# A change to a kernel

A Trainium2 kernel in Tile. Each change is traced through the code before it is run; then its result is given, and at the end why.

## The inputs

From the reference program:

~~~python
D_MODEL = 1024
BATCH = 1
SEQ = 256
DEPTH = 2
GRID_W = 64
CTX_LEN = 256
N_MIXERS = 4
Q_BLOCK = 128
ROPE_BASE = 10000.0
EPS = 1e-6
ADA_CHUNKS = 6
RET_HEADS = 4
RET_DK = D_MODEL // RET_HEADS
RET_DV = 2 * RET_DK
RET_CHUNK = 128
DIFF_HEADS = 8
DIFF_DH = D_MODEL // (2 * DIFF_HEADS)
DIFF_DV = 2 * DIFF_DH
NA_HEADS = 16
NA_DH = D_MODEL // NA_HEADS
NA_WIN_H = 8
NA_WIN_W = 16
MLA_HEADS = 16
MLA_Q_RANK = 256
MLA_KV_RANK = 128
MLA_NOPE = 64
MLA_ROPE = 32
MLA_V = 64
MLA_QK = MLA_NOPE + MLA_ROPE
FFN_HIDDEN = -(-8 * D_MODEL // (3 * 256)) * 256
HEAD_DIM = 64
ROT_DIM = HEAD_DIM // 4
ROPE_THETA = 500000.0
A_Q_HEADS = 8
A_KV_HEADS = 2
A_WINDOW = 128
B_GROUPS = ((128, 1), (512, 4), (2048, 16))
N_B_GROUPS = 3
B_HEADS_PER_GROUP = 4
D_FF = 4 * D_MODEL
PLE_DIM = 256
N_BRANCHES = 2
LN_EPS = 1e-5
DEEPNORM_ALPHA = (2 * DEPTH) ** 0.25
DEEPNORM_BETA = (8 * DEPTH) ** -0.25
A_Q_W = A_Q_HEADS * HEAD_DIM
A_KV_W = A_KV_HEADS * HEAD_DIM
B_W = B_HEADS * HEAD_DIM
def setup_inputs(seed=0):
    out = dict(first_inputs(seed))
    for name, value in second_inputs(seed + 1).items():
        if name != "x":
            out[name + "_2"] = value
    return out
def setup_inputs(seed=0):
    import zlib
    import numpy as np
    out = dict(_drawn_inputs(seed))
    spreads = {}
    factors = {'ret_norm_g': 8.0,
     'diff_q_norm_g': 8.0,
     'diff_k_norm_g': 8.0,
     'diff_lambda': 8.0,
     'diff_subln_g': 28.014,
     'b_gate_2': 8.0,
     'a_sink_2': 59.026,
     'w_branch_a_2': 3.319,
     'w_branch_b_2': 4.367,
     'b_ple_gate_2': 5.841}
    for name, (base, spread) in spreads.items():
        noise = np.random.default_rng([zlib.crc32(name.encode()), seed]).standard_normal(out[name].shape)
        drawn = base * np.exp(spread * noise) if base else spread * noise
        out[name] = __import__('jax').numpy.asarray(drawn.astype(out[name].dtype))
    for name, factor in factors.items():
        out[name] = (out[name] * factor).astype(out[name].dtype)
    return out
~~~

## The kernel

This version passes the check below. Parts that the changes do not touch are left out, as marked.

~~~python
import math
from contextlib import ExitStack
import concourse.bass as bass
import concourse.tile as tile
from concourse import bass_isa, mybir
from concourse._compat import with_exitstack
F32 = mybir.dt.float32
F32R = mybir.dt.float32r
BF16 = mybir.dt.bfloat16
AF = mybir.ActivationFunctionType
OP = mybir.AluOpType
AX = mybir.AxisListType
# ... lines 13 to 16 left out
ALPHA = 4.0 ** 0.25
# ... lines 18 to 24 left out
def tile_blocks(ctx: ExitStack, tc: tile.TileContext, a, out, stop=None):
# ... lines 26 to 39 left out
    def t2(dt=F32):
        return tp.tile([128, 512], dt, tag="t2", name="t2", bufs=4)
# ... lines 42 to 56 left out
        pe.matmul(ps, lh, rl, start=start, stop=False)
        pe.matmul(ps, lh, rh, start=False, stop=False)
        pe.matmul(ps, ll, rh, start=False, stop=stop)
    mhalf = st.tile([128, 8], F32, name="mhalf")
    pool.memset(mhalf, -0.5)
    act.activation(tiny(8), mhalf, AF.Tanh)
# ... lines 63 to 93 left out
    def rsqrt(src, n, scale, eps):
        v = tiny(8)[:, :n]
        dve.tensor_scalar(v, src, scale, eps, op0=OP.mult, op1=OP.add)
# ... lines 97 to 99 left out
    def split(src, hi, lo):
        return act.activation(hi, src, AF.Copy), dve.tensor_sub(lo, src, f(hi))
    def raw_units(src, kc, n):
        step = 1024 // n
        for k0 in range(0, kc, step):
            kk = min(step, kc - k0)
            r = wp.tile([128, 1024], F32, tag="raw", name="raw", bufs=3)[:, :kk * n]
            piece = src[:, k0:k0 + kk]
# ... lines 108 to 113 left out
            yield k0, kk, r
# ... lines 115 to 117 left out
    def step(after=None):
# ... lines 119 to 144 left out
    def units(src, kc, n):
        for k0, kk, r in raw_units(src, kc, n):
# ... lines 147 to 152 left out
            yield k0, kk, hv, lv
    def rows_view(w):
        return w.rearrange("(k p) n -> p k n", p=128)
    def proj_tok(src, kc, tiles, n=512, t_outer=0):
        ps = [acc(cols=n) for _ in tiles]
        held = []
        for k0, kk, h, l in units(src, kc, n):
            held.append((k0, kk, h, l))
            if k0 + kk < kc and k0 + kk > kc - t_outer:
                continue
            for p, (x, t0) in zip(ps, tiles):
                for j0, jj, hh, ll in held:
                    for k in range(jj):
                        kg_ = j0 + k
                        mm3(p, x.hi(kg_, t0, t0 + 128), x.lo(kg_, t0, t0 + 128), hh[:, k], ll[:, k],
                            kg_ == 0, kg_ == kc - 1)
            held = []
            yield None
        yield ps
    def run(g):
        r = None
        for r in g:
            pass
        return r
    def proj_feat(src, kc, n, x, t0, t1):
        ps = [acc(cols=t1 - t0) for _ in range(n // 128)]
        for k0, kk, h, l in units(src, kc, n):
            for i, p in enumerate(ps):
                for k in range(kk):
                    kg_ = k0 + k
                    w = slice(i * 128, (i + 1) * 128)
# ... lines 184 to 186 left out
    def rms_rows(xt):
        junk = t2().bitcast(BF16)
# ... lines 189 to 192 left out
        dve.tensor_scalar(ss[:, 2:3], ss[:, 0:1], 1.0 / D, RMS_EPS, op0=OP.mult, op1=OP.add)
        dve.scalar_tensor_tensor(ss[:, 2:3], ss[:, 1:2], 1.0 / D, ss[:, 2:3], op0=OP.mult, op1=OP.add)
# ... lines 195 to 198 left out
        act.activation(xn[1], xt[:, 512:1024], AF.Copy, scale=r)
# ... lines 200 to 207 left out
    def ln_rows(xt):
        mean, r = ln_stats(xt)
        nb = tiny(1)
        dve.scalar_tensor_tensor(nb, mean, -1.0, r, op0=OP.mult, op1=OP.mult)
        x0, x1 = xt[:, 0:512], xt[:, 512:1024]
        act.activation(x1, x1, AF.Identity, scale=r, bias=nb)
# ... lines 214 to 216 left out
        ps = tr()
# ... lines 218 to 222 left out
    def affine(src, c, hi, lo, sc, sh):
        v = t2().rearrange("p (c t) -> p c t", c=2)
        act.activation(v[:, 0], src[:, 0], AF.Identity, scale=sc(c), bias=sh(c))
        dve.tensor_scalar(v[:, 1], src[:, 1], sc(c + 1), sh(c + 1), op0=OP.mult, op1=OP.add)
        split(v, hi, lo)
    def feat_tile(xn, t, x, sc=None, sh=None):
        for k in (0, 4):
# ... lines 230 to 233 left out
            if sc:
                src, v = v, t2().rearrange("p (c t) -> p c t", c=4)
                for i in range(4):
                    if i % 2:
                        dve.tensor_scalar(v[:, i], src[:, i], sc(k + i), sh(k + i), op0=OP.mult, op1=OP.add)
                    else:
                        act.activation(v[:, i], src[:, i], AF.Identity, scale=sc(k + i), bias=sh(k + i))
            last = split(v, x.quad(k, t * 128, True), x.quad(k, t * 128, False))
        return last
    def proj_last(src, kc, tiles, epi, feat, lag=-6):
        ps = [[acc(), acc()] for _ in tiles] if len(tiles) == 2 else None
        assert ps or kc == 4
        def cols(k0, k1, n):
            return units(src[:, k0:k1, n * 512:(n + 1) * 512], k1 - k0, 512)
        for u in range(0, kc - 4, 2):
            for n in range(2):
                for _, kk, h, l in cols(u, u + 2, n):
                    for p, (x, t0) in zip(ps, tiles):
# ... lines 252 to 257 left out
        for t, (x, t0) in enumerate(tiles):
# ... lines 259 to 264 left out
            if t:
                last = feat(t - 1) if t < 3 else (feat(t - 1), last)[1]
            epi(t, p)
        if len(tiles) == 4:
# ... lines 269 to 276 left out
    def split_scaled(src, col, hi, lo):
        act.activation(hi, src, AF.Copy, scale=col)
        dve.scalar_tensor_tensor(lo, src, col, f(hi), op0=OP.mult, op1=OP.subtract)
# ... lines 280 to 290 left out
    act.activation(tc_, cT, AF.Tanh, scale=0.5)
    sT = st.tile([128, 16], F32, name="sT")
    dve.scalar_tensor_tensor(sT, tc_, 1.0, cT, op0=OP.add, op1=OP.mult)
# ... lines 294 to 306 left out
    def ada_first(q, w):
        for c in range(2):
# ... lines 309 to 314 left out
            s = t2()[0:2, 0:256]
            act.activation(s, ps, AF.Copy)
# ... lines 317 to 319 left out
            dve.scalar_tensor_tensor(mods[0][:, c, q * 2:q * 2 + 2], pt, float(c),
                                     adab[:, 0, c, q * 2:q * 2 + 2].unsqueeze(2).to_broadcast([128, 2, 2]),
                                     op0=OP.add, op1=OP.add)
    def ada_cols(l, c, n, streams, gates=None, scratch=None):
        ac = [tp.tile([128, 512], F32, tag="ad", name="ad", bufs=2) for _ in streams]
        lo, cs = c * D + n * 512, slice(n * 512, (n + 1) * 512)
# ... lines 326 to 328 left out
        for k in range(8):
            r = wp.tile([128, 512], F32, tag="rb", name="rb", bufs=2)
            nc.sync.dma_start(r, a["ada_w"][l, k * 128:(k + 1) * 128, lo:lo + 512])
            for s in streams:
# ... lines 333 to 335 left out
                else:
                    dve.scalar_tensor_tensor(ac[s], r, w, ac[s], op0=OP.mult, op1=OP.add)
            if k < 7:
                yield
        for s in streams:
            for h in range(2):
                cs = slice(n * 512 + h * 256, n * 512 + h * 256 + 256)
                rt = tp.tile([128, 256], F32, tag="ar", name="ar", bufs=1)
                pool.partition_all_reduce(rt, ac[s][:, h * 256:h * 256 + 256], 128, bass_isa.ReduceOp.add)
# ... lines 345 to 348 left out
                else:
# ... lines 350 to 352 left out
                    dve.tensor_reduce(m, rv, AX.X, OP.add)
                    j = n * 4 + h * 2
                    dve.scalar_tensor_tensor(mods[l][:, c, j:j + 2, s], m, 1.0 if c in (1, 4) else 0.0,
                                             adab[:, l, c, j:j + 2], op0=OP.add, op1=OP.add)
        yield
    def mod_fns(l, c, s):
        return (lambda k: mods[l][:, c + 1, k, s:s + 1]), (lambda k: mods[l][:, c, k, s:s + 1])
    def modulator(l, c, xs, acts):
        norm = {}
        def epi(t):
            norm[t] = rms_rows(xs[t])
        def feat(t):
            x, col, s = acts(t)
            return feat_tile(norm[t], col, x, *mod_fns(l, c, s))
        return epi, feat
    def gated(xt, ps, gate, n):
        cs = slice(n * 512, (n + 1) * 512)
        t = t2()
# ... lines 371 to 383 left out
    for s, xt in enumerate((x_lat, x_ctx)):
        xn = [rms_rows(t) for t in xt]
        v = slot(f"A{s}", F32).rearrange("p (c t) -> p c t", t=256)
        for k in range(0, 8, 2):
# ... lines 388 to 390 left out
            else:
                act.activation(v[:, k:k + 2], ps, AF.Copy)
# ... lines 393 to 398 left out
    dve.tensor_scalar(lg_d, lg_e, 2.0, None, op0=OP.add)
# ... lines 400 to 406 left out
    for n in (17, 15, 13, 11, 9, 7, 5, 3, 1):
        dve.tensor_tensor(lg_p, lg_p, lg_q, op=OP.mult)
        dve.tensor_scalar(lg_p, lg_p, 1.0 / n, None, op0=OP.add)
# ... lines 410 to 412 left out
    dve.scalar_tensor_tensor(log_gamma, lg_p, -2.0, log_gamma, op0=OP.mult, op1=OP.add)
# ... lines 414 to 429 left out
    def ret_decay(h):
# ... lines 431 to 433 left out
        u, v = t2(), t2()
        act.activation(u, cb1, AF.Exp, scale=lf, bias=lg256[:, h:h + 1])
        act.activation(v, cb1, AF.Exp, scale=lg_neg[:, 4 + h:5 + h], bias=lg256[:, 4 + h:5 + h])
        dve.tensor_tensor(dt[:, :, 0:256], v2(u), v2(v), op=OP.add)
        u, v = t2(), t2()
# ... lines 439 to 446 left out
    def ret_qk(g, qk, qkl):
        ps = run(g)
        for t in range(4):
            if t < 2:
                s, v = t2(), t2()
# ... lines 452 to 460 left out
            else:
                s = t2()
                act.activation(s, ps[t], AF.Copy)
            tk = slice(t * 128, (t + 1) * 128)
            to_feat(s, qk[:, :, tk], qkl[:, :, tk])
    def ret_in(h, g=None):
        qk, qkl = slot("A0"), slot("A1")
        qkv, qklv = [t.rearrange("p (c t) -> p c t", t=512) for t in (qk, qkl)]
        ret_qk(g or proj_tok(ret_qk_src(h), 8, tok4), qkv, qklv)
        vh, vl = [slot(t).rearrange("p (t d) -> p t d", t=4) for t in ("A2", "A3")]
        ps = run(proj_tok(wr[:, :, 2048 + h * 512:2560 + h * 512], 8, tok4))
# ... lines 472 to 474 left out
    def ret_scores(qk, qkl, dt):
        loc = slot("P4").rearrange("p (l j i) -> p l j i", l=2, j=2)
        cro = slot("P8").rearrange("p (l j i) -> p l j i", l=2, j=2)
        for c in range(2):
            for j in range(2):
# ... lines 480 to 482 left out
                kt = slice(c * 256 + j * 128, c * 256 + j * 128 + 128)
# ... lines 484 to 489 left out
    def ret_gate(h):
        sg = slot("A6", F32).rearrange("p (c t) -> p c t", c=4)
        ps = proj_feat(wr[:, :, 4096 + h * 512:4608 + h * 512], 8, 512, h0, 0, 512)
        for c in range(4):
            th = t2()
            act.activation(th, ps[c], AF.Tanh, scale=0.5)
            dve.scalar_tensor_tensor(th, th, 1.0, ps[c], op0=OP.add, op1=OP.mult)
            act.activation(sg[:, c], th, AF.Copy, scale=ret_gh[:, h * 4 + c:h * 4 + c + 1])
        return sg
    def ret_av(loc, cro, vh, vl, sg, place):
        z, zl = [slot(p) for p in place]
        zv, zlv = [t.rearrange("p (c t) -> p c t", c=4) for t in (z, zl)]
        def post(t, ps):
# ... lines 503 to 508 left out
            nb = tiny(1)
            dve.scalar_tensor_tensor(nb, mv[:, 0:1], -1.0, r, op0=OP.mult, op1=OP.mult)
            act.activation(on, ps, AF.Identity, scale=r, bias=nb)
# ... lines 512 to 514 left out
            tk = slice(t * 128, (t + 1) * 128)
# ... lines 516 to 532 left out
    def ret_out(h, z, gates):
        xs = x_lat + x_ctx
        for n in range(2):
            src = wro[:, h * 4:h * 4 + 4, n * 512:(n + 1) * 512]
            ps = run(proj_tok(src, 4, [(z, t * 128) for t in range(4)]))
            for t in range(4):
                gated(xs[t], ps[t], gates[t // 2], n)
    first = proj_tok(ret_qk_src(0), 8, tok4)
# ... lines 541 to 571 left out
    epi, feat = modulator(0, 3, x_all, lambda t: (h1, t, t // 2))
    def gated_all(xs, gates, epi):
        def f_(t, ps):
            for n in range(2):
                gated(xs[t], ps[n], gates[t // 2], n)
            epi(t)
        return f_
    proj_last(wro[:, 12:16], 4, [(pend, t * 128) for t in range(4)], gated_all(x_all, gates, epi), feat)
    feat(3)
    def done(name, xs):
        if stop != name:
            return False
        for t, x in enumerate(xs):
# ... lines 585 to 588 left out
    lamv = t2()[:, 0:256]
    pool.dma_start(lamv, a["lam"].partition_broadcast(128))
    ropeD = t2()[:, 0:256]
    pool.dma_start(ropeD, a["diff_cst"])
    ropeD_c, ropeD_s = [ropeD[:, i * 128:(i + 1) * 128].rearrange("p (t d) -> p t d", t=2) for i in range(2)]
    prod = t2()[:, 0:128].rearrange("p (a d) -> p a d", a=2)
# ... lines 595 to 597 left out
    dve.tensor_reduce(lsum, prod, AX.X, OP.add)
# ... lines 599 to 602 left out
    dve.tensor_scalar(nlam, nlam, -LAMBDA_INIT, None, op0=OP.add)
    sub_gain = st.tile([128, 1], F32, name="sub_gain")
    dve.tensor_scalar(sub_gain, sub_col, 1.0 - LAMBDA_INIT, None, op0=OP.mult)
    def gain_tables(g, scale, tabs):
        gs = t2()[:, 0:64]
        dve.tensor_scalar(gs, g, scale, None, op0=OP.mult)
# ... lines 609 to 619 left out
    def swiglu(l, x, ntok, cols, places, xs, gates, first_split, ends):
# ... lines 621 to 623 left out
        for part, (c0, c1) in enumerate(cols):
            hid = [None] * (c1 - c0)
            for c in range(c0, c1, 2):
# ... lines 627 to 636 left out
                for p, q in spans:
                    ps = [[acc(cols=q - p) for _ in range(2)] for _ in range(2)]
                    for g in range(2):
                        for k0, kk, h, lo in held[g]:
                            for s in range(2):
                                w = slice(s * 128, s * 128 + 128)
# ... lines 643 to 645 left out
                    for s in range(2):
                        i = (c - c0) % per + s
                        u = t2()[:, 0:q - p]
                        act.activation(u, ps[0][s], AF.Tanh, scale=0.5)
                        dve.scalar_tensor_tensor(u, u, 1.0, ps[0][s], op0=OP.add, op1=OP.mult)
# ... lines 651 to 654 left out
            tiles = [(hx, t * 128) for t in range(nt)]
            last = part == len(cols) - 1
            if not last or nt > 2:
                c1_ = c1 - 4 if last else c1
                for n in range(2):
                    ps = run(proj_tok(w2[:, c0:c1_, n * 512:(n + 1) * 512], c1_ - c0, tiles))
                    for t in range(nt):
                        gated(xs[t], ps[t], gates[t // 2], n)
            if last:
                if nt > 2:
                    k_ = c1 - c0 - 4
                    hx = Act(lambda k, p, q, hx=hx: hx.hi(k + k_, p, q), lambda k, p, q, hx=hx: hx.lo(k + k_, p, q))
                    tiles, c0 = [(hx, t * 128) for t in range(nt)], c1 - 4
                epi, feat = ends()
                proj_last(w2[:, c0:c1], c1 - c0, tiles, gated_all(xs, gates, epi), feat, -14)
                return feat
    gates = [slot("G0", F32), slot("G1", F32)]
    scratch = dr.tile([1, D], F32, name="gate_row")
    background("gate", 1, [ada_cols(0, 5, n, (0, 1), gates) for n in range(2)])
    background("mods", 1.6, [ada_cols(1, c, n, (0, 1)) for c in (0, 1) for n in range(2)])
    background("mods", 2.2, [ada_cols(1, 2, n, (0,), scratch=scratch) for n in range(2)])
    background("mods2", 2.2, [ada_cols(1, c, n, (0,)) for c in (3, 4) for n in range(2)])
    hl1, hc1 = [None] * 2
    def l1_in():
        nonlocal hl1, hc1
        require("mods")
        hl1, hc1 = act256(slot("H0"), slot("H1")), act256(slot("H2"), slot("H3"))
        return modulator(1, 0, x_all, lambda t: ((hl1, hc1)[t // 2], t % 2, t // 2))
    feat = swiglu(0, h1, 512, [(0, 12), (12, 22)], [("A0", "A1"), ("A2", "A3"), ("A4", "A5")], x_all, gates, 1, l1_in)
    if done("L0", x_all):
        return
    feat(3)
    wd = rows_view(a["diff_w_in"][0])
    tok2 = [(hl1, 0), (hl1, 128)]
    tokd = tok2 + [(hc1, 0), (hc1, 128)]
    def head_norm(ps, tab, t):
        u, v = t2(), t2()
        g3 = lambda x: x.rearrange("p (h d) -> p h d", h=8)
        act.activation(u, ps, AF.Square)
        ss = tiny(8)
        dve.tensor_reduce(ss, g3(u), AX.X, OP.add)
        r = rsqrt(ss, 8, 1.0 / 64, RMS_EPS)
        dve.tensor_tensor(g3(v), g3(ps), r.unsqueeze(2).to_broadcast([128, 8, 64]), op=OP.mult)
        if t is None:
            return v
        w = t2()
        v5, w5 = [x.rearrange("p (h r q d) -> p h r q d", h=8, r=2, q=2) for x in (v, w)]
        s5 = tab[:, 1, t].rearrange("p (r q d) -> p r q d", r=2, q=2)
        for q in range(2):
            for r in range(2):
                dve.tensor_tensor(w5[:, :, r, q], v5[:, :, r, 1 - q],
                                  s5[:, r, q].unsqueeze(1).to_broadcast([128, 8, 16]), op=OP.mult)
        dve.tensor_tensor(g3(u), g3(v), tab[:, 0, t].unsqueeze(1).to_broadcast([128, 8, 64]), op=OP.mult)
        dve.tensor_add(u, u, w)
        return u
    qh, ql = [slot(t).rearrange("p (h t) -> p h t", h=8) for t in ("A0", "A1")]
    def proj_pairs(src, groups):
        held = []
        for tiles in groups:
            ps = [acc() for _ in tiles]
            for i in range(4):
                if len(held) == i:
                    held.append(next(ws) if i else next(ws := units(src, 8, 512)))
                k0, kk, h, l = held[i]
                for p, (x, t0) in zip(ps, tiles):
                    for k in range(k0, k0 + kk):
# ... lines 721 to 726 stand in the diff
            yield
        for t in range(2):
            tk = slice(t * 128, (t + 1) * 128)
            to_feat(head_norm(ps[t], qtab, t), qh[:, n * 4:n * 4 + 4, tk], ql[:, n * 4:n * 4 + 4, tk], ps[t])
    def diff_k(n, places):
        kv[n, 0] = [slot(t).rearrange("p (h t) -> p h t", h=4) for t in places]
        ctx = 0
        for ps in proj_pairs(wd[:, :, 1024 + n * 512:1536 + n * 512], lat_ctx):
            if ps:
                for t in range(2):
                    tk = slice(ctx * 256 + t * 128, ctx * 256 + t * 128 + 128)
                    s = head_norm(ps[t], ktab, None if ctx else t)
                    to_feat(s, kv[n, 0][0][:, :, tk], kv[n, 0][1][:, :, tk], ps[t], kg_col if ctx else None)
                ctx = 1
            yield
    def diff_v(n, places):
        vh, vl = [slot(t).rearrange("p (t d) -> p t d", t=4) for t in places]
        ctx = 0
        for ps in proj_pairs(wd[:, :, 2048 + n * 512:2560 + n * 512], lat_ctx):
            if ps:
                for t in range(2):
                    split(ps[t], vh[:, ctx * 2 + t], vl[:, ctx * 2 + t])
                ctx = 1
            yield
        kv[n, 1] = [vh, vl]
    kv = {}
    sums = st.tile([128, 2, 16], F32, name="sums")
    def diff_attend():
        exps, pts, ons = {}, {}, {}
        def col(m, j, t):
            i = (j // 2) * 4 + t * 2 + j % 2
            return sums[:, m, i:i + 1]
        def score(j, t):
            kh, kl = kv[j // 4, 0]
            tk = slice(t * 128, t * 128 + 128)
            exps[j, t] = []
            for m in range(2):
                ps = sc()
                pr = slice(m * 64, m * 64 + 64)
                mm3(ps, qh[pr, j, tk], ql[pr, j, tk], kh[pr, j % 4], kl[pr, j % 4], True, True)
                nm = tiny(1)
                dve.tensor_reduce(nm, ps, AX.X, OP.max, negate=True)
                ex = ta()
                act.activation(ex, ps, AF.Exp, bias=nm, accum_out=col(m, j, t))
                exps[j, t].append(ex)
        def combine(j, t):
            if t == 0:
                pts[j] = [slot(g)[:, 0:1024].rearrange("p (c t) -> p c t", c=4) for g in (("P4", "C0"), ("X2", "X3"))[j % 2]]
            e0, e1 = exps.pop((j, t))
            w = tiny(2)
            dve.reciprocal(w[:, 0:1], col(1, j, t))
            dve.scalar_tensor_tensor(w[:, 1:2], col(0, j, t), nlam, w[:, 0:1], op0=OP.mult, op1=OP.mult)
            dve.scalar_tensor_tensor(e0, e1, w[:, 1:2], e0, op0=OP.mult, op1=OP.add)
            to_feat(e0, *[p[:, :, t * 128:t * 128 + 128] for p in pts[j]])
        def values(j):
            vh, vl = kv[j // 4, 1]
            pt = pts.pop(j)
            ps = tr(cols=256)
            dv = slice((j % 4) * 128, (j % 4) * 128 + 128)
            for c in range(4):
                mm3(ps, vh[:, c, dv], vl[:, c, dv], pt[0][:, c], pt[1][:, c], c == 0, c == 3)
            if j % 2 == 0:
                ons[0] = wp.tile([128, 512], F32, tag="rb", name="rb", bufs=2)
            act.activation(ons[0][:, (j % 2) * 256:(j % 2) * 256 + 256], ps, AF.Copy)
        def pair(p):
# ... lines 792 to 801 left out
            dve.tensor_reduce(sq, g4(u), AX.X, OP.add)
# ... lines 803 to 813 left out
        for u in range(20):
# ... lines 815 to 827 left out
            yield
    def weave(main, other, every=1):
        r, i = None, 0
        for r in main:
            i += 1
            if i % every == 0:
                next(other, None)
        return r
    def alongside(main, other, before):
        for i, _ in enumerate(main, 1):
            for _ in range(before.count(i)):
                next(other, None)
    o_ = []
    od = Act(lambda k, p, q: o_[k // 2][0][:, k % 2, p:q], lambda k, p, q: o_[k // 2][1][:, k % 2, p:q])
    wdo = rows_view(a["diff_w_out"][0])
    def diff_out():
        ps = [[acc() for _ in range(2)] for _ in range(2)]
        held = []
        for p in range(4):
            for n in range(2):
                for k0, kk, h, l in units(wdo[:, p * 2:p * 2 + 2, n * 512:(n + 1) * 512], 2, 512):
                    held.append((n, p * 2, kk, h, l))
                if p < 3:
                    for t in range(2):
                        out_mm(ps, t, held)
                    held = []
                    yield
        for t in range(2):
            out_mm(ps, t, held)
            if t:
                feat(0)
            epi(t, ps[t])
        yield
    def out_mm(ps, t, held):
        tk = (t * 128, t * 128 + 128)
        for n, k0, kk, h, l in held:
            for k in range(kk):
                mm3(ps[t][n], od.hi(k0 + k, *tk), od.lo(k0 + k, *tk), h[:, k], l[:, k], k0 + k == 0, k0 + k == 7)
    streams = {"q": diff_q(0), "Q": diff_q(1), "k": diff_k(0, ("A2", "A3")), "v": diff_v(0, ("A4", "A5")),
               "K": diff_k(1, ("A6", "P8")), "V": diff_v(1, ("A2", "A3")), "a": diff_attend(), "o": diff_out()}
    def emit(order):
        for c in order:
            next(streams[c], None)
    emit('qqqqqqvvvvvvvvvvvkkkkkkkkkk')
    gates = [slot("G0", F32)]
    act.dma_start(gates[0], scratch[0].partition_broadcast(128))
    for n in range(2):
        ns = slice(n * 512, (n + 1) * 512)
        b = t2()
        act.dma_start(b, a["ada_b"][1, 2 * D + n * 512:2 * D + n * 512 + 512].partition_broadcast(128))
        dve.tensor_add(gates[0][:, ns], gates[0][:, ns], b)
    emit('QQaQQaQQKaKKaKKaKKaKKaKaVVaVVVaVVVaVVVa')
    require("mods2")
    epi, feat = modulator(1, 3, x_lat, lambda t: (h2, t, 0))
    epi = gated_all(x_lat, gates, epi)
    h2 = act256(slot("H0"), slot("H1"))
    emit('oaoaoaoaoaoaaaoo')
    feat(1)
    if done("diff", x_lat):
        return
    gates = [slot("G0", F32)]
    background("gate", 0.5, [ada_cols(1, 5, n, (0,), gates) for n in range(2)])
    hm = None
    def l2_in():
        nonlocal hm
# ... lines 893 to 899 stand in the diff
    pool.dma_start(m0, a["masks"][:, 0:1024])
    pool.dma_start(m1, a["masks"][:, 1024:1536])
    mask_a = m0[:, 0:512].rearrange("p (t k) -> p t k", t=2)
    mask_b = [m0[:, 512:1024].rearrange("p (t k) -> p t k", t=2),
              m1[:, 0:256].unsqueeze(1).to_broadcast([128, 2, 256]),
              m1[:, 256:512].unsqueeze(1).to_broadcast([128, 2, 256])]
    gbh = st.tile([128, 2, 16], F32, name="gbh")
    dve.tensor_scalar(gbh, gate_b, 0.5, None, op0=OP.mult)
    xs = x_lat
    def gain(l, i):
        g, b = slot("X2", F32), slot("X3", F32)
        names = (("ln1_g_2", "ln1_b_2"), ("ln2_g_2", "ln2_b_2"))[i // 2]
        pool.dma_start(g, a[names[0]][l].partition_broadcast(128))
        pool.dma_start(b, a[names[1]][l].partition_broadcast(128))
        return g, b
    def post_norm(l, i, late=-150):
        g, b = gain(l, i)
        with tc.high_priority(offset=late):
            for t in range(2):
                dve.tensor_tensor(xs[t], xs[t], g, op=OP.mult)
                dve.tensor_add(xs[t], xs[t], b)
    for l in range(2):
        wi = rows_view(a["w_in_2"][l])
        tokm = [(hm, 0), (hm, 128)]
        qka = [slot(t)[:, 0:1536].rearrange("p (h t) -> p h t", t=256) for t in ("A0", "A1")]
        qb = [slot(t)[:, 0:1536].rearrange("p (h t) -> p h t", t=256) for t in ("A2", "A3")]
        kb = [slot(t)[:, 0:1536].rearrange("p (h t) -> p h t", t=256) for t in ("A4", "A5")]
        va_t = [slot("G1"), slot("D4")]
        vb_t = [slot("P8"), slot("A6"), slot("P4")]
        for t in va_t + vb_t:
            pool.memset(f(t), 0.0)
        def va(kt, hl, kvh, odd):
            o = hl * 320 + kvh * 128 + (0 if odd else 64)
            return va_t[kt][:, o:o + 128]
        def vb_place(pair, arr):
            if pair < 4:
                return vb_t[pair // 2], arr * 384 + (pair % 2) * 192
            if pair == 4:
                return vb_t[2], arr * 192
            return vb_t[arr // 2], 1536 + (arr % 2) * 192
        def vb(kt, hl, head):
            t, o = vb_place(head // 2, kt * 2 + hl)
            o += (head % 2) * 64
            return t[:, o:o + 128]
        def rope(s, c0, nh, t):
            x = s[:, c0:c0 + nh * 64].rearrange("p (h d) -> p h d", d=64)
            uv = tp.tile([128, 512], F32, tag="ad", name="ad", bufs=2)[:, 0:256]
            u, v = [uv[:, i * 128:i * 128 + nh * 16].rearrange("p (h d) -> p h d", d=16) for i in range(2)]
            dve.tensor_tensor(u, x[:, :, 0:16], rope2_c[:, t].unsqueeze(1).to_broadcast([128, nh, 16]), op=OP.mult)
            for q in range(2):
                dve.tensor_tensor(v[:, :, q * 8:q * 8 + 8], x[:, :, 8 - q * 8:16 - q * 8],
                                   rope2_s[:, t, q * 8:q * 8 + 8].unsqueeze(1).to_broadcast([128, nh, 8]), op=OP.mult)
            dve.tensor_add(x[:, :, 0:16], u, v)
        def pairs_to_feat(srcs, npairs, dst, p0):
            for p in range(0, npairs, 2):
                m = min(2, npairs - p)
                ps = tr(cols=m * 256)
                for i in range(m):
                    for t in range(2):
                        pe.transpose(ps[:, i * 256 + t * 128:i * 256 + t * 128 + 128],
                                     srcs[t][:, (p + i) * 128:(p + i + 1) * 128], ident)
                split(ps.rearrange("p (c t) -> p c t", c=m), dst[0][:, p0 + p:p0 + p + m], dst[1][:, p0 + p:p0 + p + m])
        def v_split(ps, views):
# ... lines 963 to 969 stand in the diff
                if nb == 1:
                    s3 = ps[t][:, 128:256].rearrange("p (g d) -> p g d", g=2)
                    o3 = [va_t[t][:, hl * 320 + 64:hl * 320 + 320].rearrange("p (g z) -> p g z", g=2)[:, :, 0:64] for hl in range(2)]
                    split(s3, *o3)
                if nb >= 4:
                    h0_ = 0 if nb == 4 else 4
                    for pr in (0, 2) if nb == 4 else (2, 4, 5):
                        if nb == 4 and pr:
                            continue
                        npr = 1 if pr >= 4 else 2
                        c0 = (256 if nb == 4 else 0) + (pr * 2 - h0_) * 64
                        s4 = ps[t][:, c0:c0 + npr * 128].rearrange("p (a b d) -> p a b d", a=npr, b=2)
                        o4 = []
                        for hl in range(2):
                            vt, o = vb_place(pr, t * 2 + hl)
                            o4.append(vt[:, o:o + npr * 192].rearrange("p (a b d) -> p a b d", a=npr, b=3)[:, :, 0:3:2])
                        split(s4, *o4)
                if nb == 5:
                    continue
                s = t2()
                if nb in (0, 2):
                    act.activation(s, ps[t], AF.Copy, scale=0.125)
                    rope(s, 0, 8, t)
                elif nb == 1:
                    act.activation(s[:, 0:128], ps[t][:, 0:128], AF.Copy)
                    act.activation(s[:, 256:512], ps[t][:, 256:512], AF.Copy, scale=0.125)
                    rope(s, 0, 2, t)
                    rope(s, 256, 4, t)
                    dup = t2()[:, 0:256]
                    act.copy(dup.rearrange("p (g b d) -> p g b d", g=2, b=2),
                                     s[:, 0:128].rearrange("p (g d) -> p g d", g=2).unsqueeze(2).to_broadcast([128, 2, 2, 64]))
                    srcs.append((dup, s[:, 256:512]))
                else:
                    w = 512 if nb == 3 else 256
                    act.activation(s[:, 0:w], ps[t][:, 0:w], AF.Copy)
                    rope(s, 0, w // 64, t)
                if nb != 1:
                    srcs.append(s)
            if nb == 0:
                pairs_to_feat(srcs, 4, qka, 0)
            elif nb == 1:
                pairs_to_feat([s[0] for s in srcs], 2, qka, 4)
                pairs_to_feat([s[1] for s in srcs], 2, qb, 0)
            elif nb == 2:
                pairs_to_feat(srcs, 4, qb, 2)
            elif nb == 3:
                pairs_to_feat(srcs, 4, kb, 0)
            elif nb == 4:
                pairs_to_feat(srcs, 2, kb, 4)
        def scores(q, k, base, qp, kp, mask, mx):
            s = ta().rearrange("p (t k) -> p t k", t=2)
            pr = slice(base, base + 64)
            for t in range(2):
                ps = sc(cols=256)
                tk = slice(t * 128, t * 128 + 128)
                mm3(ps, q[0][pr, qp, tk], q[1][pr, qp, tk], k[0][pr, kp], k[1][pr, kp], True, True)
                dve.tensor_tensor_reduce(out=s[:, t], in0=ps, in1=mask[:, t], scale=1.0, scalar=-3e38, op0=OP.add,
                                         op1=OP.max, accum_out=mx[:, t:t + 1])
            return s
        def probs_to_feat(s, hi, lo):
            ps = tr()
            for k in range(2):
                for t in range(2):
# ... lines 1033 to 1044 left out
        def weigh(s, r, ps, v, first, last):
            dve.tensor_scalar(s[:, 0], s[:, 0], r[:, 0:1], None, op0=OP.mult)
            act.activation(s[:, 1], s[:, 1], AF.Copy, scale=r[:, 1:2])
            pt = place()
            probs_to_feat(s, pt[:, 0], pt[:, 1])
            for kt in range(2):
                ks = slice(kt * 256, kt * 256 + 256)
                mm3(ps, v(kt, 0), v(kt, 1), pt[:, 0, ks], pt[:, 1, ks], first and kt == 0, last and kt == 1)
        def attend_a():
# ... lines 1054 to 1057 left out
            def finish(h, s, mx):
# ... lines 1059 to 1065 left out
                dve.tensor_tensor(sm, sm, es, op=OP.add)
# ... lines 1067 to 1074 left out
            for h in range(8):
# ... lines 1076 to 1079 left out
                yield
            finish(*last)
            yield
        def attend_b():
# ... lines 1084 to 1087 left out
            def soft(ss, mx):
# ... lines 1089 to 1095 left out
                dve.tensor_reduce(sd, sm.rearrange("p g t -> p t g"), AX.X, OP.add)
# ... lines 1097 to 1101 left out
            for g in range(3):
                ss.append(start(0, g, mx))
                yield
            for n in range(4):
# ... lines 1106 to 1109 left out
                for g in range(3):
# ... lines 1111 to 1115 left out
                    yield
                if n % 2:
                    split(out[0], ob[0][:, n // 2], ob[1][:, n // 2])
                ss, mx = nxt, nmx
        def gating():
            gt = [slot(t, F32).rearrange("p (c t) -> p c t", t=256) for t in ("A0", "A1")]
            for c in range(0, 16, 2):
                ps = [acc(cols=256) for _ in range(2)]
                for k0, kk, h, lo in units(wi[:, :, 3072 + c * 128:3328 + c * 128], 8, 256):
                    yield
                    for i in range(2):
                        w = slice(i * 128, (i + 1) * 128)
                        for k in range(kk):
                            mm3(ps[i], h[:, k, w], lo[:, k, w], hm.hi(k0 + k, 0, 256), hm.lo(k0 + k, 0, 256),
                                k0 + k == 0, k0 + k == 7)
                for i in range(2):
                    act.activation(gt[c // 8][:, c % 8 + i], ps[i], AF.Tanh, scale=0.5, bias=gbh[:, l, c + i:c + i + 1])
            yield gt
        run(qkv(0))
        run(qkv(1))
        att = attend_a()
        for nb in (2, 3, 4, 5):
            weave(qkv(nb), att, 2)
        run(att)
        att = attend_b()
        gt = weave(gating(), att)
        run(att)
        xoa = Act(lambda k, p, q: oa[0][:, k, p:q], lambda k, p, q: oa[1][:, k, p:q])
        xob = Act(lambda k, p, q: ob[0][:, k, p:q], lambda k, p, q: ob[1][:, k, p:q])
        wa, wb = rows_view(a["w_branch_a_2"][l]), rows_view(a["w_branch_b_2"][l])
        mm = act256(slot("A4"), slot("A5"))
        for c in range(0, 8, 2):
            cs = slice(c * 128, c * 128 + 256)
            ya = proj_feat(wa[:, :, cs], 4, 256, xoa, 0, 256)
            yb = proj_feat(wb[:, :, cs], 2, 256, xob, 0, 256)
            for i in range(2):
                u = t2()
                dve.scalar_tensor_tensor(u[:, 0:256], gt[0][:, c + i], 1.0, ya[i], op0=OP.add, op1=OP.mult)
                dve.scalar_tensor_tensor(u[:, 256:512], gt[1][:, c + i], 1.0, yb[i], op0=OP.add, op1=OP.mult)
                dve.tensor_add(u[:, 0:256], u[:, 0:256], u[:, 256:512])
                act.activation(mm.hv[:, c + i], u[:, 0:256], AF.Copy, scale=0.5)
                dve.scalar_tensor_tensor(mm.lv[:, c + i], u[:, 0:256], 0.5, f(mm.hv[:, c + i]), op0=OP.mult, op1=OP.subtract)
        hp = act256(slot("H0"), slot("H1"))
        rows = {}
        def epi(t, ps):
            for n in range(2):
                x = xs[t][:, n * 512:(n + 1) * 512]
                dve.scalar_tensor_tensor(x, x, ALPHA, ps[n], op0=OP.mult, op1=OP.add)
            rows[t] = ln_rows(xs[t])
        def feat(t):
            feat_tile(rows[t], t, hp, lambda c: lnv[:, l, 0, c:c + 1], lambda c: lnv[:, l, 1, c:c + 1])
        pin = t2()
        pool.dma_start(pin.rearrange("p (k t) -> p k t", k=2), rows_view(a["pT"][l]))
        psp = slot("G0")
        split(pin, psp[:, 0:512], psp[:, 512:1024])
        pv = psp.rearrange("p (l k t) -> p l k t", l=2, k=2)
        xp = Act(lambda k, p, q: pv[:, 0, k, p:q], lambda k, p, q: pv[:, 1, k, p:q])
        bple = slot("D4", F32)
        pool.dma_start(bple, a["b_ple_gate_2"][l].partition_broadcast(128))
        wg, wp_ = rows_view(a["w_ple_gate_2"][l]), rows_view(a["w_ple_2"][l])
        proj_last(rows_view(a["w_out_2"][l]), 8, [(mm, 0), (mm, 128)], epi, feat)
        ple = [slot("G1", F32), slot("P4", F32)]
        for n in range(2):
# ... lines 1179 to 1188 stand in the diff
        for c in range(0, 32, 2):
            if c % 8 == 0:
                th, tl = [slot(p).rearrange("p (c t) -> p c t", t=256) for p in places[c // 8]]
            for i, ps in enumerate(proj_feat(wu[:, :, c * 128:c * 128 + 256], 8, 256, hp, 0, 256)):
                u = t2()
                act.activation(u[:, 0:256], ps, AF.Relu)
                dve.tensor_tensor(u[:, 256:512], u[:, 0:256], u[:, 0:256], op=OP.mult)
                j = c % 8 + i
# ... lines 1197 to 1213 stand in the diff
        else:
            g2, b2 = gain(1, 2)
        def epi(t, ps):
            for n in range(2):
                x = xs[t][:, n * 512:(n + 1) * 512]
                dve.tensor_tensor(x, x, ps[n], op=OP.add)
            if l == 0:
                rows[t] = ln_rows(xs[t])
                return
            mean, r = ln_stats(xs[t])
            for n in range(2):
                ns = slice(n * 512, (n + 1) * 512)
                x = xs[t][:, ns]
# ... lines 1227 to 1239 stand in the diff
    f32 = np.float32
    r = {}
    r["x"] = g("x")[0]
    r["ctx"] = g("ctx")[0]
    for n in ("ada_w", "ada_b", "ret_w_in", "ret_w_out", "diff_w_in", "diff_w_out", "ffn_w_in", "ffn_w_out",
              "w_in_2", "w_branch_a_2", "w_branch_b_2", "w_out_2", "w_up_2", "w_down_2", "w_ple_gate_2",
              "b_ple_gate_2", "w_ple_2", "ln1_g_2", "ln1_b_2", "ln2_g_2", "ln2_b_2"):
        r[n] = g(n)
    r["pT"] = g("p_2")[:, 0].transpose(0, 2, 1)
    def feat(v):
        return v.reshape(-1, v.shape[-1] // 128, 128).transpose(2, 0, 1)
    c = np.stack([feat(g("c"))[:, 0], feat(g("c_ctx")[None])[:, 0]], axis=-1).reshape(128, 16)
    ln = np.stack([g(n) for n in ("ln1_g_2", "ln1_b_2", "ln2_g_2", "ln2_b_2")], axis=1)
    r["vec"] = np.concatenate([c, feat(g("ada_b")).reshape(128, 96), feat(g("ret_norm_g")).reshape(128, 16),
                               feat(g("b_gate_2")).reshape(128, 32), feat(ln.reshape(8, 1024)).reshape(128, 64),
                               np.tile(g("diff_k_norm_g").reshape(-1), 2)[:, None], g("diff_subln_g").reshape(-1)[:, None]], axis=1)
    r["row"] = np.concatenate([g(n).reshape(-1) for n in ("ret_decay_logit", "diff_q_norm_g", "diff_k_norm_g", "a_sink_2")])
    r["lam"] = g("diff_lambda").reshape(-1)
    pos = np.arange(256)
    def rope2d(d):
        half, qt = d // 2, d // 4
        inv = np.power(f32(10000.0), -np.arange(qt, dtype=f32) / f32(qt)).astype(f32)
        cs, sn = [], []
        for p in (pos // 64, pos % 64):
            ang = (p.astype(f32)[:, None] * inv[None, :]).astype(f32).astype(np.float64)
            cs += [np.cos(ang), np.cos(ang)]
            sn += [-np.sin(ang), np.sin(ang)]
        return [tiles(np.concatenate(v, axis=1).astype(f32)) for v in (cs, sn)]
    def tiles(m):
        return m.reshape(2, 128, -1).transpose(1, 0, 2).reshape(128, -1)
    inv2 = np.power(f32(500000.0), -np.arange(0, 16, 2, dtype=f32) / f32(16)).astype(f32)
    ang2 = (pos.astype(f32)[:, None] * inv2[None, :]).astype(f32).astype(np.float64)
    r2c = tiles(np.concatenate([np.cos(ang2)] * 2, axis=1).astype(f32))
    r2s = tiles(np.concatenate([-np.sin(ang2), np.sin(ang2)], axis=1).astype(f32))
    r["cst"] = np.concatenate([np.eye(128, dtype=f32), r2c, r2s], axis=1)
    r["diff_cst"] = np.concatenate(rope2d(64), axis=1)
    rel = tiles((pos[None, :] - pos[:, None]).astype(f32))
    r["ret_cst"] = np.concatenate([rel] + rope2d(256), axis=1)
    dist = np.abs(pos[:, None] - pos[None, :])
    neg = f32(-1e30)
    m = lambda ok: np.where(ok, f32(0), neg).astype(f32)
    r["masks"] = np.concatenate([tiles(m(dist <= 128)), tiles(m(dist <= 64)), tiles(m(dist % 4 == 0))[:, :256],
                                 tiles(m(dist % 16 == 0))[:, :256]], axis=1)
    return {k: np.ascontiguousarray(v) for k, v in r.items()}
_OUTS = [((1, 256, 1024), 'float32')]
def kernel(**inputs):
    import numpy as _np
    import concourse.bacc as _bacc
    import concourse.tile as _tile
    from concourse import mybir as _mybir
    from concourse.bass_utils import run_bass_kernel_spmd as _run
    nc = _bacc.Bacc("TRN2", target_bir_lowering=False, num_devices=1)
    arrays, aps = {}, {}
    for name, arr in _layouts(inputs).items():
        arrays[f"in_{name}_dram"] = arr
        aps[name] = nc.dram_tensor(f"in_{name}_dram", arr.shape, _mybir.dt.from_np(arr.dtype), kind="ExternalInput").ap()
    out = nc.dram_tensor("out_0_dram", (256, 1024), _mybir.dt.float32, kind="ExternalOutput").ap()
    with _tile.TileContext(nc, schedule_with_timeline_sim=True) as tc:
        tile_blocks(tc, aps, out)
    r = _run(nc, [arrays], core_ids=[0])
    return r.results[0]["out_0_dram"].reshape(1, 256, 1024)
~~~

## The check

Each version is built for the chip and then run in the instruction-level simulator with its race detector on. The run must end, and the outputs must be finite and agree with the reference within bounds. A version can fail by a data race, a semaphore race, a deadlock, NaN or inf, wrong values, a read of memory that it has not written, or a refusal by the build. The simulator fills memory that was never written with NaN and refuses most reads of bytes that still belong to an earlier tile. Tile gives a tile its slot at its first write; tiles of one tag take their slots in the order in which the code first writes them, while other ready work may be reordered; a deadlock over slots is found when the kernel is built.

## Change 1, to the kernel above

~~~diff
--- before.py
+++ after.py
@@ -721,6 +721,14 @@
                         mm3(p, x.hi(k, t0, t0 + 128), x.lo(k, t0, t0 + 128), h[:, k - k0], l[:, k - k0], k == 0, k == 7)
                 yield None
             yield ps
+    def proj_ahead(src, tiles, between):
+        ps = []
+        for r in proj_pairs(src, [[t] for t in tiles]):
+            if r:
+                ps += r
+                if len(ps) == 1:
+                    between()
+        yield ps
     lat_ctx = [tok2, [(hc1, 0), (hc1, 128)]]
     def diff_q(n):
         for ps in proj_pairs(wd[:, :, n * 512:(n + 1) * 512], [tok2]):
@@ -893,7 +901,7 @@
         hm = act256(slot("H2"), slot("H3"))
         return (lambda t: None), (lambda t: feat_tile([x_lat[t][:, 0:512], x_lat[t][:, 512:1024]], t, hm))
     feat = swiglu(1, h2, 256, [(0, 22)], [("A0", "A3"), ("A1", "A4"), ("A2", "A5")], x_lat, gates, 0, l2_in)
-    feat(1)
+    second = lambda: feat(1)
     if done("L1", x_lat):
         return
     m0, m1 = slot("C0", F32), slot("C1", F32)
@@ -963,7 +971,7 @@
             for src, hi, lo in views:
                 split(src, hi, lo)
         def qkv(nb):
-            for ps in proj_tok(wi[:, :, nb * 512:(nb + 1) * 512], 8, tokm):
+            for ps in proj_ahead(wi[:, :, 0:512], tokm, second) if nb == 0 else proj_tok(wi[:, :, nb * 512:(nb + 1) * 512], 8, tokm):
                 yield
             srcs = []
             for t in range(2):
@@ -1179,10 +1187,22 @@
             pl = run(proj_tok(wp_[:, :, n * 512:(n + 1) * 512], 2, [(xp, 0), (xp, 128)]))
             for t in range(2):
                 act.activation(ple[n][:, t * 512:t * 512 + 512], pl[t], AF.Copy)
-        feat(1)
-        post_norm(l, 0)
+        def second(feat=feat):
+            feat(1)
+            post_norm(l, 0)
         if done(f"mix{l}", xs):
             return
+        for n in range(2):
+            ns = slice(n * 512, (n + 1) * 512)
+            pg = run(proj_ahead(wg[:, :, ns], [(hp, 0), (hp, 128)], (lambda: None) if n else second))
+            for t in range(2):
+                u = t2()
+                dve.tensor_tensor(u, pg[t], bple[:, ns], op=OP.add)
+                act.activation(u, u, AF.Tanh, scale=0.5)
+                dve.scalar_tensor_tensor(u, u, 1.0, ple[n][:, t * 512:t * 512 + 512], op0=OP.add, op1=OP.mult)
+                x = xs[t][:, ns]
+                act.activation(x, x, AF.Copy, scale=ALPHA)
+                dve.scalar_tensor_tensor(x, u, 0.5, x, op0=OP.mult, op1=OP.add)
         places = [("A0", "A4"), ("A1", "A5"), ("A2", "A6"), ("A3", "P8")]
         wu = rows_view(a["w_up_2"][l])
         hid = []
@@ -1197,17 +1217,6 @@
                 split(u[:, 256:512], th[:, j], tl[:, j])
                 hid.append((th[:, j], tl[:, j]))
         hx = Act(lambda k, p, q: hid[k][0][:, p:q], lambda k, p, q: hid[k][1][:, p:q])
-        for n in range(2):
-            ns = slice(n * 512, (n + 1) * 512)
-            pg = run(proj_tok(wg[:, :, ns], 8, [(hp, 0), (hp, 128)]))
-            for t in range(2):
-                u = t2()
-                dve.tensor_tensor(u, pg[t], bple[:, ns], op=OP.add)
-                act.activation(u, u, AF.Tanh, scale=0.5)
-                dve.scalar_tensor_tensor(u, u, 1.0, ple[n][:, t * 512:t * 512 + 512], op0=OP.add, op1=OP.mult)
-                x = xs[t][:, ns]
-                act.activation(x, x, AF.Copy, scale=ALPHA)
-                dve.scalar_tensor_tensor(x, u, 0.5, x, op0=OP.mult, op1=OP.add)
         rows = {}
         if l == 0:
             hm = act256(slot("H2"), slot("H3"))
@@ -1227,13 +1236,14 @@
                 dve.scalar_tensor_tensor(x, x, mean, g2[:, ns], op0=OP.subtract, op1=OP.mult)
                 dve.scalar_tensor_tensor(x, x, r, b2[:, ns], op0=OP.mult, op1=OP.add)
                 nc.sync.dma_start(out[t * 128:(t + 1) * 128, ns], x)
-        def feat(t):
+        def feat(t, l=l):
             if l == 0:
                 feat_tile(rows[t], t, hm, lambda c: lnv[:, 0, 2, c:c + 1], lambda c: lnv[:, 0, 3, c:c + 1])
         proj_last(rows_view(a["w_down_2"][l]), 32, [(hx, 0), (hx, 128)], epi, feat)
-        feat(1)
         if l == 0:
-            post_norm(0, 2)
+            def second(feat=feat):
+                feat(1)
+                post_norm(0, 2)
 def _layouts(i):
     import numpy as np
     g = lambda n: np.asarray(i[n], dtype=np.float32) if np.asarray(i[n]).dtype == np.float32 else np.asarray(i[n])
~~~

### Trace

1. Hunks, in order.
 - `proj_ahead` wraps `proj_pairs` with one token tile per group. It uses the `acc` PSUM tag and the weight unit tags.
 - `feat(1)` after `swiglu(1, ...)` becomes `second = lambda: feat(1)`. It touches `hm` (H2, H3) and `tr`.
 - `qkv(0)` uses `proj_ahead(..., second)`.
 - The mixer's `feat(1)` and `post_norm(l, 0)` become `second(feat=feat)`. The gate loop moves ahead of the up projection and calls it for n = 0. It touches X2, X3, `xs`, `ple` (G1, P4), `bple` (D4), `hp`.
 - The old gate loop is removed.
 - The last `feat` binds `l=l`; its `feat(1)` and `post_norm(0, 2)` become a new `second`, for l = 0 only.

2. `proj_ahead` by hand. `groups = [[(hm,0)],[(hm,128)]]`. The first group allocates one `acc()`, and i = 0..3 pulls four units; at 1024 // 512 = 2 k-blocks each, that covers k = 0..7. Each trip yields None, which `if r` skips. Then `yield ps` gives a one-element list, `len(ps) == 1`, and `between()` runs while `proj_pairs` is suspended. On resumption the second group allocates its `acc()`, finds `len(held) == 4` so no unit is pulled, and reads columns 128..255. `ps` reaches length 2, `between` is not repeated, and the single `yield ps` gives `[tile0, tile1]`, the shape that `pg[t]` and `ps[t]` expect. The `start` and `stop` conditions are `k == 0, k == 7` per group. Each group has its own accumulator, so neither zero region is cleared by the other provided the two are separate banks. The 512 fp32 columns of one `acc()` fill one 2 KiB bank, as the Trainium skill's PSUM page gives it, so two live accumulators cannot share one. Closed.

3. Are four held weight units too many? `diff_k` and `diff_v` already hold four units of 8 x 512 across two groups, so the unit tags have at least four live places at that size. The added danger is a unit requested between the groups, which would wait for a held one, while the held one waits for the second group. `between()` runs `feat_tile`, and possibly `post_norm`. The printed part of `feat_tile` allocates `t2` and splits; `post_norm` makes two row DMAs and vector operations. Neither printed body calls `units`. Background `step` is left out, but it is not called in those printed bodies. No such wait appears.

4. Which `feat` does the first `second` call? The lambda reads the cell `feat` late. At l = 0, `run(qkv(0))` comes before `def feat(t)` of the mixer, so the cell still holds the value returned by `swiglu`, whose lambda is `feat_tile([x_lat...], t, hm)`. `hm` was set in `l2_in` by `nonlocal hm`. It is reassigned only at the later `hm = act256(slot("H2"), slot("H3"))`, after `qkv(0)`. Between the old and new call sites come mask DMAs into C0 and C1, `gbh`, and memsets of G1, D4, P8, A6, P4; none writes `x_lat` or `hm`. So the tile-1 columns of `hm` are written in code order before the second group reads them. `qkv(1)` onward and `gating` come later still. Closed.

5. Mixer `second`. `def second(feat=feat)` freezes the mixer's `feat`. That body reads `rows`, `hp` and `l` late. It is called inside the n = 0 gate product, before the FFN's `rows = {}`, so `rows[1]` is what the mixer's `epi(1)` stored. `proj_last` has already called `feat(0)` under `if t`, with t = 1, so `hp` columns 0..127 are written before the first group. `feat(1)` writes 128..255 before the second group. Closed.

6. Values of `xs`. Order needed: `feat(1)` reads the unscaled normalised rows, then the affine, then ALPHA, then the gated embedding, then the FFN sum. In `second`, `feat(1)` is followed by `post_norm(l, 0)`. The `pg` loop runs only after `run(proj_ahead)` returns, so `act.activation(x, x, AF.Copy, scale=ALPHA)` follows the affine for both halves, n = 1 included. The up projection reads `hp`, not `xs`. The FFN `epi` adds after it. The arithmetic is unchanged. The negative priority in `post_norm` alters choice among ready work only; the dependence through `xs` still orders it, since Tile tracks read and write hazards.

7. Could `t2`, with `bufs=4`, deadlock? The gate loop makes four `u` tiles over n and t, each held until `dve.scalar_tensor_tensor(x, u, 0.5, x, ...)`, which waits for `post_norm`. `post_norm` takes X2 and X3, and no `t2`. It must wait for `feat(1)` to read the rows; that call's `t2` tiles are first written before any `u` in code order, so they receive places first. `up`'s later `t2` tiles wait behind the `u` tiles, and no `u` depends on them. No cycle.

8. Slots of the moved gate loop. `ple` uses G1 and P4, `bple` D4. They are written before the loop by `act.activation(ple[n]...)` and the bias DMA. Moving the reads earlier shortens their lives. FFN `places` take A0..A6 and P8, none of these. `hp` is still read by the up projection afterwards. No read of a reused slot.

9. End of l = 0. `feat(t, l=l)` binds 0, so when the call comes during l = 1, `if l == 0` still holds; without that default the write of `hm` would be skipped. `rows` is not replaced in l = 1 until after `qkv`, and `hm` is not replaced in l = 1 at all. So `feat_tile(rows[1], 1, hm, ...)` is right, with `lnv[:, 0, 2]` fixed. `post_norm(0, 2)` has literal arguments and runs before l = 1's mixer `epi` touches `xs`. For l = 1 the dropped `feat(1)` had an empty body, and the output DMA is in `epi`. `second` is redefined in l = 1 before its gate call.

10. Deferred `gain(0, 2)` now stands after l = 1's memsets of G1, D4, P8, A6, P4 on the same Pool engine. P8 and A6 wait for the down projection's reads of `hid`. Those matmuls need neither X2 nor X3, and the down projection's completion does not wait on `post_norm(0, 2)`. So even in strict Pool order there is no cycle. The prior X2 and X3 tiles end with `post_norm(0, 0)`. `place()` is left out, but any attention use comes after `qkv(1)`, still after this gain in code order. Closed.

11. PSUM progress: the first group's accumulator is held across `feat(1)`, whose transposes use `tr`. `proj_tok` on four tiles already holds four `acc` places, and two are needed here. Matmuls complete in program order, as the Trainium skill's TensorE page states. The transposes are emitted between the groups and wait on finished rows and on `tr` places that earlier work frees without the second group, so no loop arises. No new engine and operand pairing appears, since every added instruction is an existing call moved.

12. Weighing: the riskiest access is the second group's read of `hm` columns 128..255 in l = 1. It is closed by `def feat(t, l=l)` and by `between()` preceding the second group. No fault was found; residual doubt lies in the left-out unit and slot helpers. The forecast is that it passes.

Verdict before the run: it passes the check (chance of passing: 89 in 100).

### Result

The version passed the check.

## Why change 1 passed

A near version read memory that it had not written, or went out of bounds:

~~~text
RuntimeError: Attempt to read data for sbuf tensor H2_14919 (id: 2259) accessed memory that's potentially conflicting with
  - H2_10754 (line 39, id: 1683)
~~~

From that version to this one:

~~~diff
--- before.py
+++ after.py
@@ -902,4 +902,5 @@
         return (lambda t: None), (lambda t: feat_tile([x_lat[t][:, 0:512], x_lat[t][:, 512:1024]], t, hm))
     feat = swiglu(1, h2, 256, [(0, 22)], [("A0", "A3"), ("A1", "A4"), ("A2", "A5")], x_lat, gates, 0, l2_in)
+    second = lambda: feat(1)
     if done("L1", x_lat):
         return
@@ -971,5 +972,5 @@
                 split(src, hi, lo)
         def qkv(nb):
-            for ps in proj_ahead(wi[:, :, 0:512], tokm, lambda: feat(1)) if nb == 0 else proj_tok(wi[:, :, nb * 512:(nb + 1) * 512], 8, tokm):
+            for ps in proj_ahead(wi[:, :, 0:512], tokm, second) if nb == 0 else proj_tok(wi[:, :, nb * 512:(nb + 1) * 512], 8, tokm):
                 yield
             srcs = []
@@ -1187,11 +1188,12 @@
             for t in range(2):
                 act.activation(ple[n][:, t * 512:t * 512 + 512], pl[t], AF.Copy)
-        feat1 = lambda: feat(1)
-        post_norm(l, 0)
+        def second(feat=feat):
+            feat(1)
+            post_norm(l, 0)
         if done(f"mix{l}", xs):
             return
         for n in range(2):
             ns = slice(n * 512, (n + 1) * 512)
-            pg = run(proj_ahead(wg[:, :, ns], [(hp, 0), (hp, 128)], (lambda: None) if n else feat1))
+            pg = run(proj_ahead(wg[:, :, ns], [(hp, 0), (hp, 128)], (lambda: None) if n else second))
             for t in range(2):
                 u = t2()
@@ -1235,10 +1237,12 @@
                 dve.scalar_tensor_tensor(x, x, r, b2[:, ns], op0=OP.mult, op1=OP.add)
                 nc.sync.dma_start(out[t * 128:(t + 1) * 128, ns], x)
-        def feat(t):
+        def feat(t, l=l):
             if l == 0:
                 feat_tile(rows[t], t, hm, lambda c: lnv[:, 0, 2, c:c + 1], lambda c: lnv[:, 0, 3, c:c + 1])
         proj_last(rows_view(a["w_down_2"][l]), 32, [(hx, 0), (hx, 128)], epi, feat)
         if l == 0:
-            post_norm(0, 2)
+            def second(feat=feat):
+                feat(1)
+                post_norm(0, 2)
 def _layouts(i):
     import numpy as np
~~~

The place most likely to break is the second token group of `qkv(0)` when `l` is 1. It reads columns 128 to 255 of the `hm` allocated in the l = 0 FFN from `slot("H2"), slot("H3")`. `proj_ahead` calls `between()` after the first group. By then the loop variable is 1, while the FFN's `feat` writes only under `if l == 0`. `def feat(t, l=l)` keeps 0 there, so `second`, with `feat=feat`, fills those columns before the second group's matmuls.

The near version had `def feat(t)` and passed `lambda: feat(1)`. In l = 1 that call read l as 1 and wrote nothing. Those columns, 128 to 255 of the new `hm`, then still held an older tile's bytes. The message's H2_14919 against H2_10754 is likely this `hm` against the one from `l2_in`. The rule is Python's late binding of a closure variable, from the code; the refusal is the simulator's.

`second` also puts `feat(1)` before `post_norm`. The near version ran `post_norm` first. If the rows are views of `xs`, as the in-place `act.activation(x1, x1, ...)` suggests, tile 1's affine would have been applied twice; not run as a separate failure.

On a chip. No chip run of this version is shown, and a pass in the simulator leaves that open.

The trace in hindsight. Step 9 decided it: it says that without the default "the write of `hm` would be skipped", which is the near version's failure. Step 6 closed the order of `feat(1)` and `post_norm`, and step 4 the first call through `second`. The recount agrees: four units of two k-blocks cover k = 0 to 7, and n and t give four `u` tiles. Steps 3, 10 and 11 rested partly on left-out helpers (the unit and slot code, `place()`, the transposes of `feat_tile`); the pass settles their doubts about a deadlock over slots, which is found when the kernel is built.

To carry over. When a closure's call moves from one loop iteration into the next, check each outer name it reads late (here `l`, `rows`, `hm`, `feat`) for its value at the new call. Check too that in-place updates such as `post_norm` still follow the read.
